# A change to a kernel

A Trainium2 kernel in Tile. Each change is traced through the code before it is run; then its result is given, and at the end why.

## The inputs

From the reference program:

~~~python
D_MODEL = 1024
BATCH = 1
SEQ = 256
DEPTH = 1
ATTN_HEADS = 6
ATTN_HEAD_DIM = 64
ATTN_WIDTH = ATTN_HEADS * ATTN_HEAD_DIM
MOBA_BLOCK = 256
MOBA_TOPK = 3
MOBA_QUERY_CHUNK = 64
SSD_HEADS = 6
SSD_HEAD_DIM = 64
SSD_WIDTH = SSD_HEADS * SSD_HEAD_DIM
SSD_GROUPS = 2
SSD_STATE = 128
SSD_CONV = 4
SSD_CHUNK = 128
XBC_WIDTH = SSD_WIDTH + 2 * SSD_GROUPS * SSD_STATE
POOL_WINDOWS = (2, 4, 8, 16)
POOL_GROUPS = len(POOL_WINDOWS)
POOL_GROUP_DIM = 64
POOL_WIDTH = POOL_GROUPS * POOL_GROUP_DIM
MIX_WIDTH = ATTN_WIDTH + SSD_WIDTH + POOL_WIDTH
IN_PROJ_WIDTH = 3 * ATTN_WIDTH + SSD_WIDTH + XBC_WIDTH + SSD_HEADS + POOL_WIDTH
FFN_HIDDEN = ((8 * D_MODEL // 3 + 255) // 256) * 256
NORM_EPS = 1e-6
NEG_INF = -1e30
CTX_LEN = 256
GRID_W = 64
N_HEADS = 8
HEAD_DIM = 64
D_ATTN = N_HEADS * 2 * HEAD_DIM
D_HYENA = D_MODEL
SHORT_CONV = 3
FILTER_EMB = 33
FILTER_ORDER = 64
DECAY_TARGET = 1e-2
FAST_DECAY_PCT = 0.3
SLOW_DECAY_PCT = 1.5
D_FF = 2816
ROPE_THETA = 10000.0
def setup_inputs(seed=0):
    out = dict(first_inputs(seed))
    for name, value in second_inputs(seed + 1).items():
        if name != "x":
            out[name + "_2"] = value
    return out
def setup_inputs(seed=0):
    import zlib
    import numpy as np
    out = dict(_drawn_inputs(seed))
    spreads = {}
    factors = {'conv_b': 3.688,
     'b_ada_2': 3.528,
     'norm_g_2': 4.758,
     'hy_conv_b_2': 8.0,
     'filt_b1_2': 6.502,
     'filt_b2_2': 5.885,
     'filt_b3_2': 4.794,
     'filt_freq_2': 8.0,
     'lambda_k1_2': 8.0,
     'subln_g_2': 8.0}
    for name, (base, spread) in spreads.items():
        noise = np.random.default_rng([zlib.crc32(name.encode()), seed]).standard_normal(out[name].shape)
        drawn = base * np.exp(spread * noise) if base else spread * noise
        out[name] = jnp.asarray(drawn.astype(out[name].dtype))
    for name, factor in factors.items():
        out[name] = (out[name] * factor).astype(out[name].dtype)
    return out
~~~

## The kernel

This version passes the check below. Parts that the changes do not touch are left out, as marked.

~~~python
import math
from contextlib import ExitStack
import numpy as np
import concourse.bass as bass
import concourse.tile as tile
import concourse.bacc as bacc
from concourse import mybir
from concourse.bass_utils import run_bass_kernel_spmd
F32 = mybir.dt.float32
F32R = mybir.dt.float32r
I32 = mybir.dt.int32
AF = mybir.ActivationFunctionType
OP = mybir.AluOpType
AX = mybir.AxisListType
T = 256
DM = 1024
HID1 = 2816
HID2 = 2816
# ... lines 19 to 25 left out
def groups_of(npairs, per):
    out = []
    i = 0
    while i < npairs:
        n = min(per, npairs - i)
        out.append((i, n))
# ... lines 32 to 40 left out
PARAMS = Cols()
for _name, _n in (("norm_ffn", 8), ("norm_g", 48), ("b_ada", 72),
# ... lines 43 to 49 left out
def rows(v):
    v = np.asarray(v).reshape(1, -1)
    return np.broadcast_to(v, (128, v.shape[1]))
def pad128(v):
    out = np.zeros((128, 1), np.float32)
    out[:v.shape[0], 0] = v
    return out
def kblocks(w):
    k, n = w.shape
    return w.reshape(k // 128, 128, n).transpose(1, 0, 2)
def chunked(w, width=CHUNK):
    k, n = w.shape
    return np.ascontiguousarray(
        w.reshape(k // 128, 128, n // width, width).transpose(2, 1, 0, 3))
def wide(w):
    k, n = w.shape
    return np.ascontiguousarray(
        w.reshape(2, k // 256, 128, n // 512, 512).transpose(3, 0, 2, 1, 4))
def down_groups(w, groups):
    return np.concatenate([wide(w[p0 * 256:(p0 + n) * 256]).reshape(-1) for p0, n in groups])
CAT_ORDER = (4, 5, 6, 7, 3, 0, 1, 2)
GRP1 = groups_of(HID1 // 256, 4)
GRP2 = groups_of(HID2 // 256, 4)
def const_tables():
# ... lines 74 to 83 left out
    for g, w in enumerate((2, 4, 8, 16)):
# ... lines 85 to 122 left out
    lo = math.log(1e-2) / 1.5
    hi = math.log(1e-2) / 0.3
    sd = np.arange(DM - 1, dtype=f32) / f32(DM - 1)
    deltas = np.concatenate([f32(lo) * (f32(1) - sd) + f32(hi) * sd, [f32(hi)]]).astype(f32)
    arg = (-tl[:, None] * np.abs(deltas)[None, :]).astype(f32)
    dec = np.exp(arg.astype(np.float64)).astype(f32)
    t["decay"] = dec[even_odd].reshape(2, 128, DM).transpose(1, 0, 2)
    return {k: np.ascontiguousarray(v.astype(np.float32)) for k, v in t.items()}
def prep(i):
    a = {}
    g = {k: np.asarray(v) for k, v in i.items()}
    a["x"] = g["x"].reshape(2, 128, DM)
    a["ctx"] = g["ctx_2"].reshape(2, 128, DM)
    a["gmix"] = np.ascontiguousarray(cols(g["norm_mix"]))
    a["gfin"] = g["norm_final"].reshape(1, DM)
    p = {
        "norm_ffn": cols(g["norm_ffn"]),
# ... lines 140 to 161 left out
    a["w_out"] = wide(g["w_out"][0].reshape(8, 128, DM)[list(CAT_ORDER)].reshape(DM, DM))
    a["w_gu"] = chunked(g["w_gate_up"][0])
    a["w_dn"] = down_groups(g["w_down"][0], GRP1)
    a["w_ada"] = np.ascontiguousarray(g["w_ada_2"][0].T.reshape(72, 128, DM))
    for s in range(2):
        a[f"w_fi{s}"] = chunked(g["w_ff_in_2"][0, s])
        a[f"w_fo{s}"] = down_groups(g["w_ff_out_2"][0, s], GRP2)
# ... lines 169 to 175 left out
    a["fw4"] = np.ascontiguousarray(np.concatenate([g["filt_w4_2"][0][:, :DM], g["filt_w4_2"][0][:, DM:]], axis=0))
    a.update(const_tables())
    return a
def body(ctx, tc, A, out, dbg=None):
    nc = tc.nc
    V, S, P, PE = nc.vector, nc.scalar, nc.gpsimd, nc.tensor
    dbg = dbg or {}
    cst = ctx.enter_context(tc.tile_pool(name="cst", bufs=1))
    wp = ctx.enter_context(tc.tile_pool(name="wp", bufs=1))
# ... lines 185 to 188 left out
    def view(t, shape):
        n = 1
        for d_ in shape[1:]:
            n *= d_
        v = t[0:shape[0], 0:n]
        if len(shape) == 3:
            v = v.rearrange("p (a b) -> p a b", a=shape[1])
        elif len(shape) == 4:
            v = v.rearrange("p (a b c) -> p a b c", a=shape[1], b=shape[2])
        elif len(shape) == 5:
            v = v.rearrange("p (a b c d) -> p a b c d", a=shape[1], b=shape[2], c=shape[3])
        return v
    def new(pool, cap, shape, dt, name, tag, bufs):
        return view(pool.tile([128, cap], dt, name=name, tag=tag, bufs=bufs), shape)
    def s8(name, shape, dt=F32):
        return new(big, 2048, shape, dt, name, "s8", NB8)
    def t2(name, shape, dt=F32):
# ... lines 206 to 213 stand in the diff
        return new(tmp, 16, shape, F32, name, "tiny", 16)
    def mm_ps(name, shape):
        return new(psp, 512, shape, F32, name, "mm", 4)
    def sm_ps(name, shape):
        return new(psp, 512, shape, F32, name, "sm", 4)
    def show(name, ap):
        if name in dbg:
            nc.sync.dma_start(dbg[name], ap)
    def f(ap):
        return ap.bitcast(F32)
    x = s8("x", [128, 2, DM])
    ident = cst.tile([128, 128], F32, name="ident")
    prm = cst.tile([128, PARAMS.n], F32, name="prm")
    gmix = cst.tile([128, 8], F32, name="gmix")
    for tb in range(2):
# ... lines 229 to 233 left out
    def pc(name, j=0, n=1):
        o, _ = PARAMS.at[name]
        return prm[:, o + j:o + j + n]
    ones = cst.tile([128, 128], F32, name="ones")
    V.memset(ones, 1.0)
    def split(src, hi, lo, eng=None):
        S.copy(hi, src)
        (eng or V).tensor_tensor(lo, src, f(hi), op=OP.subtract)
    def chunk(src, kb, w, eng=None, parts=2, apart=False):
        raw = new(wp, 2048, [128, kb, w], F32, "raw", "raw", 3)
        h0 = (kb + 1) // 2
        halves_ = ((0, h0), (h0, kb))
        if parts == 2:
            nc.sync.dma_start(raw, src)
        else:
            for a, b in halves_:
                nc.sync.dma_start(raw[:, a:b], src[:, a:b])
        his, los = [], []
        for (a, b), eng in zip(halves_, eng if isinstance(eng, tuple) else (eng, eng)):
            if not apart:
                hi = new(wp, 1024, [128, b - a, w], F32R, "whi", "whi", 4)
                lo = new(wp, 1024, [128, b - a, w], F32R, "wlo", "wlo", 4)
            elif a == 0:
                whole = [s8("wbig", [128, kb, w], F32R) for _ in range(2)]
            if apart:
                hi, lo = (t[:, a:b] for t in whole)
            n = 2 * (b - a) // parts
            for c in range(0, b - a, n):
                split(raw[:, a + c:a + c + n], hi[:, c:c + n], lo[:, c:c + n], eng)
            his.append(hi)
            los.append(lo)
        def get(k, c0, c1):
            i, kk = (0, k) if k < h0 else (1, k - h0)
            return his[i][:, kk, c0:c1], los[i][:, kk, c0:c1]
        return get
    def flat(name, off, kb, w=CHUNK):
        src = A[name]
# ... lines 271 to 274 left out
        PE.matmul(ps, wh, xh, start=first, stop=False)
        PE.matmul(ps, wh, xl, start=False, stop=False)
        return PE.matmul(ps, wl, xh, start=False, stop=last)
    def fm_block(ps, get, c0, hh, hl, ks):
        for n, k in enumerate(ks):
            mm = mm3(ps, get(k, c0, c0 + 128), (hh(k), hl(k)), n == 0, n == len(ks) - 1)
        return mm
    def fm_pair(items, hh, hl, ks):
        for n, k in enumerate(ks):
            for ps, get, c0 in items:
                mm3(ps, get(k, c0, c0 + 128), (hh(k), hl(k)), n == 0, n == len(ks) - 1)
    def tm_block(ps, get, w, hh, hl, tb, ks):
        t0 = tb * 128
        for n, k in enumerate(ks):
            wh, wl = get(k, 0, w)
            xh, xl = hh(k)[:, t0:t0 + 128], hl(k)[:, t0:t0 + 128]
            PE.matmul(ps, xh, wh, start=n == 0, stop=False)
            PE.matmul(ps, xh, wl, start=False, stop=False)
            PE.matmul(ps, xl, wh, start=False, stop=n == len(ks) - 1)
    def wide_part(ps, get, hh, hl, tb, k0, n, first, last):
        t0 = tb * 128
        for i in range(n):
            wh, wl = get(i, 0, 512)
            xh, xl = hh(k0 + i)[:, t0:t0 + 128], hl(k0 + i)[:, t0:t0 + 128]
# ... lines 299 to 301 left out
    def kb_of(t):
        return lambda k: t[:, k, :]
    def rsqrt(y, m, n):
# ... lines 305 to 308 left out
        for _ in range(3):
# ... lines 310 to 312 left out
    def sumsq(dst, src, eng=None):
        n = src.shape[-1]
        jk = new(tmp, 512, [128, n], F32, "jq", "t2", 6) if n <= 512 else wada("jq", [128, n])
        if eng is V:
# ... lines 317 to 319 left out
    def rstd(parts, scale=None):
        k = parts.shape[1]
        m = tiny("m", [128, k])
        mh = tiny("mh", [128, k])
        y = tiny("y", [128, k])
        h = tiny("h", [128, k])
        col = [slice(j, j + 1) for j in range(k)]
        if scale is None:
            for j, c in enumerate(col):
                V.tensor_scalar(m[:, c], parts[:, j, 0:1], parts[:, j, 1:2], EPS * DM, op0=OP.add, op1=OP.add)
        else:
            for j, c in enumerate(col):
                V.tensor_scalar(m[:, c], parts[:, j, 0:1], parts[:, j, 1:2], scale[:, c], op0=OP.add, op1=OP.mult)
            for j, c in enumerate(col):
                V.tensor_scalar(m[:, c], m[:, c], scale[:, c], EPS * DM, op0=OP.mult, op1=OP.add)
        V.tensor_scalar(y.bitcast(I32), m.bitcast(I32), -0.5, 1597463007.0 + 5 * 2 ** 23, op0=OP.mult, op1=OP.add)
        V.tensor_scalar(mh, m, -0.5 / DM, None, op0=OP.mult)
        for _ in range(3):
            for c in col:
                V.scalar_tensor_tensor(h[:, c], y[:, c], y[:, c], mh[:, c], op0=OP.mult, op1=OP.mult)
            for c in col:
                V.scalar_tensor_tensor(y[:, c], h[:, c], 1.5, y[:, c], op0=OP.add, op1=OP.mult)
        return y
    def by_token(src, r, share=()):
        xn = s8("xn", [128, 2, DM])
        for tb in range(2):
            for c in range(2):
                cs = slice(c * 512, c * 512 + 512)
                if tb == 1 and c in share:
                    V.tensor_scalar(xn[:, tb, cs], src[:, tb, cs], r[tb], None, op0=OP.mult)
                else:
# ... lines 351 to 358 stand in the diff
                V.tensor_scalar(xn[:, cs], src[:, cs], r, None, op0=OP.mult)
            else:
                S.activation(xn[:, cs], src[:, cs], AF.Copy, scale=r)
        return xn
    def halves(r):
        return [r[:, tb:tb + 1] for tb in range(2)]
    def turn(src, p, ps=None, tbs=(0, 1)):
        if ps is None:
            ps = sm_ps("tr", [128, 2, T])
        for i in range(2):
            b = 2 * p + i
            for tb in tbs:
                PE.transpose(ps[:, i, tb * 128:tb * 128 + 128], src[:, tb, b * 128:b * 128 + 128], ident)
        return ps
    def scaled(ps, p, gcol, shift, hi, lo):
        if shift is None:
            for i in range(2):
                S.activation(hi(2 * p + i), ps[:, i], AF.Copy, scale=gcol(2 * p + i))
                V.scalar_tensor_tensor(lo(2 * p + i), ps[:, i], gcol(2 * p + i), f(hi(2 * p + i)),
                                       op0=OP.mult, op1=OP.subtract)
            return
        t = t2("nt", [128, 2, T])
        for i in range(2):
            b = 2 * p + i
            S.activation(t[:, i], ps[:, i], AF.Identity, bias=shift(b), scale=gcol(b))
            V.tensor_copy(hi(b), t[:, i])
            V.tensor_tensor(lo(b), t[:, i], f(hi(b)), op=OP.subtract)
# ... lines 386 to 412 stand in the diff
        nc.sync.dma_start(dst, bass.AP(tensor=grows.tensor, offset=grows.offset + i * DM, ap=[[0, 128], [1, DM]]))
    def bcast_tok(r):
        ps = sm_ps("rb", [128, T])
        for j in range(2):
            b = t1("rbc", [128, 128])
            V.tensor_copy(b, r[:, j:j + 1].to_broadcast([128, 128]))
            PE.matmul(ps[:, j * 128:j * 128 + 128], b, ident, start=True, stop=True)
        return ps
    def pair_new(nm):
        return s8(nm + "h", [128, 8, T], F32R), s8(nm + "l", [128, 8, T], F32R)
    def wada(name, shape):
        return new(tmp, DM, shape, F32, name, "wada", 3)
    hh, hl = pair_new("hx")
    K8 = list(range(8))
    HH, HL = kb_of(hh), kb_of(hl)
    get0 = chunk(A["w_in"][0], 8, 256, parts=4)
# ... lines 429 to 431 left out
    for tb in range(2):
        for c in range(2):
            sumsq(sq0[:, tb, c:c + 1], x[:, tb, c * 512:c * 512 + 512], V if tb else None)
    r0 = rstd(sq0)
# ... lines 436 to 438 left out
    cc = s8("cc", [128, 2, DM])
    mod = cst.tile([128, 72], F32, name="mod")
    modc = cst.tile([128, 40], F32, name="modc")
    def ada(j0, j1):
        for c in range(j0, j1):
            w = wada("wada", [128, DM])
            nc.sync.dma_start(w, A["w_ada"][c])
            if c < 40:
                jk = wada("jk", [128, DM])
                V.scalar_tensor_tensor(jk, w, 1.0, cc[:, 1], op0=OP.mult, op1=OP.mult, accum_out=modc[:, c:c + 1])
            V.scalar_tensor_tensor(w, w, 1.0, cc[:, 0], op0=OP.mult, op1=OP.mult, accum_out=mod[:, c:c + 1])
    kscr = nc.dram_tensor("kscr", [128, 4, DM], F32, kind="Internal").ap()
    fs = cst.tile([128, 8], F32, name="fsum")
    def hyena_filter():
# ... lines 453 to 464 left out
        for l in range(3):
# ... lines 466 to 470 left out
            V.tensor_scalar(y, ps, pc(("fb1", "fb2", "fb3")[l])[0:M_], pc("ffreq")[0:M_], op0=OP.add, op1=OP.mult)
            n = t1("fn", [M_, T])
            V.tensor_scalar(n, y, 1.0 / (2 * math.pi), MAGIC, op0=OP.mult, op1=OP.add)
            V.tensor_scalar(n, n, MAGIC, None, op0=OP.subtract)
# ... lines 475 to 481 left out
        fwt = s8("fwt", [128, 2048])
        fw4 = fwt[:, 0:DM]
        tf = fwt[:, DM:DM + 512].rearrange("p (a b) -> p a b", a=4)
# ... lines 485 to 487 left out
        for hf in range(2):
            cs = slice(hf * 512, hf * 512 + 512)
            fsd = s8("fsd", [128, 2, 2, 512])
            fab = []
            for tb in range(2):
                dec = t2("dec", [128, 512])
# ... lines 494 to 498 left out
                a = t2("fa", [128, 512])
# ... lines 500 to 504 left out
                V.tensor_tensor(fsd[:, 1, tb], a, dec, op=OP.subtract)
# ... lines 506 to 508 left out
                fab.append(a)
# ... lines 510 to 518 left out
            fsds.append(fsd)
            yield
        for hf, fsd in enumerate(fsds):
            cs = slice(hf * 512, hf * 512 + 512)
            for i in range(2):
                parts = []
                for par in (i, 1 - i):
                    ps = sm_ps("ks", [128, 512])
                    PE.matmul(ps, tf[:, 2 * par + i], fsd[:, i, par], start=True, stop=True)
                    kt = t2("kt", [128, 512])
                    S.copy(kt, ps)
                    parts.append(kt)
                ks = t2("kt", [128, 512])
                P.tensor_tensor(ks, parts[0], parts[1], op=OP.add)
                P.tensor_tensor(parts[0], parts[0], parts[1], op=OP.subtract)
                for m, k_ in enumerate((ks, parts[0])):
                    nc.sync.dma_start(kscr[:, 2 * i + m, cs], k_)
                yield
    filt = hyena_filter()
    next(filt)
    xc = s8("xc", [128, 7, T])
    qk1 = s8("qk1", [128, 6, T])
    vz1 = s8("vz1", [128, 6 * T])
    v1 = vz1[:, 0:768].rearrange("p (b c) -> p b c", b=2)
    z1 = vz1[:, 768:1536].rearrange("p (b c) -> p b c", b=3)
    plm = s8("plm", [128, 3, 2, 16 + T])
# ... lines 545 to 547 left out
    def evac_win(ps, items):
        for j, (nm, i) in enumerate(items):
            src = ps[j]
            if nm == "xbc":
# ... lines 552 to 555 left out
                S.activation(t, src, AF.Identity, bias=pc("conv_b", i), scale=pc("conv_w", 3 * 7 + i))
                for k in range(3):
                    d = 3 - k
                    V.scalar_tensor_tensor(t[:, d:], src[:, :T - d], pc("conv_w", k * 7 + i), t[:, d:],
                                           op0=OP.mult, op1=OP.add)
                S.activation(xc[:, i], t, AF.Silu)
            elif nm == "q":
                V.scalar_tensor_tensor(qk1[:, i], src, 0.125, rb0, op0=OP.mult, op1=OP.mult)
            elif nm == "k":
                V.tensor_tensor(qk1[:, 3 + i], src, rb0, op=OP.mult)
            elif nm == "p":
# ... lines 567 to 571 left out
    def win_chunk(c):
        get = chunk(A["w_in"][c], 8, 256, (None, P if c in (1,2,3,4,5,6,7,8,) else None)) if c else get0
        if c == 0:
            ps = [mm_ps("win", [128, T]) for _ in range(2)]
            fm_pair([(ps[ob], get, ob * 128) for ob in range(2)], HH, HL, K8)
        else:
            ps = mm_ps("win", [128, 2, T])
            ps = [ps[:, ob] for ob in range(2)]
            for ob in range(2):
                mm = fm_block(ps[ob], get, ob * 128, HH, HL, K8)
            win_mm[c] = mm.ins
        evac_win(ps, WIN_BLOCKS[2 * c:2 * c + 2])
    def v_chunk(nm, w):
        getv = chunk(A[nm], 8, w, (None, P))
        ps = mm_ps("p" + nm, [128, 2, w])
        for tb in range(2):
            tm_block(ps[:, tb], getv, w, HH, HL, tb, K8)
# ... lines 589 to 597 left out
    next(filt)
    win_chunk(2)
    ps = v_chunk("w_v1", 134)
    nc.sync.dma_start(tri, A["tri"])
    nc.sync.dma_start(smask, A["smask"])
    for tb in range(2):
        S.activation(v1[:, tb, 256:384], ps[:, tb, 0:128], AF.Copy, scale=r0[:, tb:tb + 1])
        V.scalar_tensor_tensor(dtr[:, tb], ps[:, tb, 128:134], r0[:, tb:tb + 1], pc("dt_bias", 0, 6),
# ... lines 606 to 614 left out
    V.tensor_scalar(den, ab, 2.0, None, op0=OP.add)
    V.reciprocal(den, den)
    V.tensor_tensor(ab, ab, den, op=OP.mult)
    s2_ = tiny("s2", [128, 2, 6])
    V.tensor_tensor(s2_, ab, ab, op=OP.mult)
# ... lines 620 to 623 left out
    V.scalar_tensor_tensor(pol, pol, 2.0, ab, op0=OP.add, op1=OP.mult)
    dt = tiny("dt", [128, 2, 6])
    V.scalar_tensor_tensor(dt, dtr, 0.0, pol, op0=OP.max, op1=OP.add)
    dta = tiny("dta", [128, 2, 6])
    V.scalar_tensor_tensor(dta, dt, -1.0, bc6(al), op0=OP.mult, op1=OP.mult)
    ps = sm_ps("acu", [128, 2, 6])
# ... lines 630 to 634 left out
    ps = sm_ps("tot", [128, 6])
    PE.matmul(ps, ones, dta[:, 0], start=True, stop=True)
    dend = tiny("dend", [128, 6])
    V.tensor_tensor(dend, ps, acum[:, 0], op=OP.subtract)
    S.activation(dend, dend, AF.Exp)
    ssb = s8("ssb", [128, 2048])
# ... lines 641 to 645 left out
        ps = sm_ps("xT", [128, 6, 64])
# ... lines 647 to 650 left out
    ps = sm_ps("bT", [128, 2, 128])
# ... lines 652 to 655 left out
    ps = sm_ps("stt", [128, 6, 64])
# ... lines 657 to 660 left out
    ps = sm_ps("G", [128, 4, 128])
# ... lines 662 to 666 left out
    def ssd_decay(h):
# ... lines 668 to 673 left out
        M = t2("M", [128, 3, 128])
        S.activation(M[:, 2], psa[:, 1], AF.Exp)
        for c in range(2):
            V.scalar_tensor_tensor(M[:, c], psa[:, c], acum[:, c, h:h + 1], smask, op0=OP.subtract, op1=OP.add)
# ... lines 678 to 682 left out
    for b in range(3):
        psy = sm_ps("psy", [128, T])
        for hh_ in range(2):
# ... lines 686 to 689 left out
            M = Ms.pop(h)
# ... lines 691 to 693 left out
        V.scalar_tensor_tensor(xc[:, b], xc[:, b], pc("d_skip", b), psy, op0=OP.mult, op1=OP.add)
    next(filt)
    win_chunk(5)
    next(filt)
    csrc = A["cc"]
    nc.sync.dma_start(cc, bass.AP(tensor=csrc.tensor, offset=csrc.offset, ap=[[0, 128], [DM, 2], [1, DM]]))
# ... lines 700 to 714 left out
    ps = sm_ps("gst", [128, 2, 2])
    for tb in range(2):
# ... lines 717 to 723 left out
    for tb in range(2):
        RB = t2("RB", [128, 2, 192])
        V.tensor_copy(RB, r[:, tb, :, None].to_broadcast([128, 2, 192]))
        rbs.append(RB.rearrange("p a b -> p (a b)"))
    for b in range(3):
        ps = sm_ps("rbg", [128, T])
        for tb in range(2):
            PE.matmul(ps[:, tb * 128:tb * 128 + 128], rbs[tb][:, b * 128:b * 128 + 128], ident, start=True, stop=True)
        t = t1("nt", [128, T])
        V.scalar_tensor_tensor(t, ys[:, b], pc("ssd_norm", b), ps, op0=OP.mult, op1=OP.mult)
        split(t, ch[:, 3 + b], cl[:, 3 + b])
    pinv = t2("pinv", [128, 2, T])
# ... lines 736 to 742 left out
    P.tensor_tensor(A0[:, :, D], pl[:, :, D], pl[:, :, sh(1)], op=OP.add)
    P.tensor_tensor(A1[64:128, 0, D], A0[64:128, 0, D], A0[64:128, 0, sh(2)], op=OP.add)
    P.tensor_tensor(A1[:, 1, D], A0[:, 1, D], A0[:, 1, sh(2)], op=OP.add)
    P.tensor_copy(A1[0:64, 0, D], A0[0:64, 0, D])
    P.tensor_tensor(A0[:, 1, D], A1[:, 1, D], A1[:, 1, sh(4)], op=OP.add)
    P.tensor_tensor(A1[64:128, 1, D], A0[64:128, 1, D], A0[64:128, 1, sh(8)], op=OP.add)
    P.tensor_copy(A1[0:64, 1, D], A0[0:64, 1, D])
    P.tensor_tensor(A1[:, :, D], A1[:, :, D], pinv, op=OP.mult)
    P.tensor_tensor(A1[:, :, D], A1[:, :, D], pl[:, :, D], op=OP.subtract)
    for b in range(2):
        ps = sm_ps("pp", [128, T])
        PE.matmul(ps, pw[:, b], A1[:, b, D], start=True, stop=True)
        S.activation(ch[:, 6 + b], ps, AF.Copy, scale=pc("pool_scale", b))
        V.scalar_tensor_tensor(cl[:, 6 + b], ps, pc("pool_scale", b), f(ch[:, 6 + b]), op0=OP.mult, op1=OP.subtract)
    for c in (6, 7, 8):
        win_chunk(c)
    ps = v_chunk("w_v0", 256)
    for tb in range(2):
        S.activation(v1[:, tb, 0:256], ps[:, tb], AF.Copy, scale=r0[:, tb:tb + 1])
    def att_soft(h):
# ... lines 763 to 767 left out
        sm = t2("sm", [128, 3, 128])
        nm = tiny("nm", [128, 2])
        ssum = tiny("ssum", [128, 2])
        for i, (c0, c1) in enumerate(((1, 3), (0, 1))):
# ... lines 772 to 776 left out
        for i, (c0, c1) in enumerate(((1, 3), (0, 1))):
# ... lines 778 to 784 left out
    for b in range(3):
        po = sm_ps("po", [128, T])
        for hh_ in range(2):
# ... lines 788 to 791 left out
            next(filt, None)
            sm = Ps.pop(h)
# ... lines 794 to 796 left out
            PT = t2("PT", [128, 3, 128])
            S.copy(PT, pt)
            PE.matmul(po[o:o + 64, :], v1[:, 0, h * 64:h * 64 + 64], PT[:, 0:2].rearrange("p a c -> p (a c)"),
                      start=True, stop=False)
            PE.matmul(po[o:o + 64, 128:256], v1[:, 1, h * 64:h * 64 + 64], PT[:, 2], start=False, stop=True)
        split(po, ch[:, b], cl[:, b])
    show("cat_h", f(ch))
    show("cat_l", f(cl))
    CH, CL = (lambda i: ch[:, CAT_ORDER[i]]), (lambda i: cl[:, CAT_ORDER[i]])
    sq1 = tiny("sq1", [128, 2, 2])
    hh, hl = pair_new("hf")
    HFH, HFL = kb_of(hh), kb_of(hl)
    wps = {(c, tb): mm_ps("wo", [128, 512]) for c in range(2) for tb in range(2)}
    for c in range(2):
        get = chunk(A["w_out"][c, 0], 4, 512, P)
# ... lines 812 to 826 stand in the diff
            d = x[:, tb, c * 512:c * 512 + 512]
            V.tensor_tensor(d, d, wps[c, tb], op=OP.add)
            sumsq(sq1[:, tb, c:c + 1], d)
# ... lines 830 to 862 stand in the diff
        ga = chunk(A[wname][p], 8, 256)
        ua = chunk(A[wname][npairs + p], 8, 256)
        pg = [mm_ps("pg", [128, 512]) for _ in range(2)]
        pu = [mm_ps("pu", [128, 512]) for _ in range(2)]
        if p == 0:
            for s_ in (1, 0):
                cs = slice(s_ * T, s_ * T + T)
                SH, SL = (lambda k: jh(k)[:, cs]), (lambda k: jl(k)[:, cs])
                for ob in range(2):
                    fm_pair([(pg[ob][:, cs], ga, ob * 128), (pu[ob][:, cs], ua, ob * 128)], SH, SL, K8)
        else:
            for ps, get in ((pg, ga), (pu, ua)):
                for ob in range(2):
                    fm_block(ps[ob], get, ob * 128, jh, jl, K8)
        for ob in range(2):
            a = new(tmp, 512, [128, 512], F32, "sg", "sg", 2)
            S.activation(a, pg[ob], AF.Silu)
            ins = V.tensor_tensor(a, a, pu[ob], op=OP.mult)
            split(a, hid[q][:, 0, ob], hid[q][:, 1, ob])
        return ins
    def piece(wdn, off, n, c, half, eng=None):
        return chunk(flat(wdn, off + (2 * c + half) * n * 128 * 512, n, 512), n, 512, eng)
    def down(wdn, off, kb, streams, first, last, tail=False, eng=None, ahead={}):
        n = kb // 2
        def load(c, half, eng=None):
            return ahead.get((c, half)) or piece(wdn, off, n, c, half, eng)
        if tail:
            (h_, l_), sink = streams[0]
            ps = {(c, tb): mm_ps("pd", [128, 512]) for c in range(2) for tb in range(2)}
            for c in range(2):
                get = load(c, 0)
                for tb in range(2):
                    wide_part(ps[c, tb], get, h_, l_, tb, 0, n, True, False)
            gets = [load(c, 1) for c in range(2)]
            for tb in range(2):
                for c in range(2):
                    wide_part(ps[c, tb], gets[c], h_, l_, tb, n, n, False, True)
                    sink(ps[c, tb], c, tb, first, last)
            return
        for c in range(2):
            ps = {(i, tb): mm_ps("pd", [128, 512]) for i in range(len(streams)) for tb in range(2)}
            for half in range(2):
                get = load(c, half, eng if c == 1 else None)
                for i, ((h_, l_), sink) in enumerate(streams):
                    for tb in range(2):
# ... lines 908 to 919 stand in the diff
            acc = (lambda k: hid[k // 4][:, (k // 2) % 2, 0, k % 2], lambda k: hid[k // 4][:, (k // 2) % 2, 1, k % 2])
            last = gi == len(groups) - 1
            if last and hook:
                hook()
            down(wdn, off, 2 * n, [(acc, sink)], gi == 0, last, tail and last)
            off += 2 * n * 128 * DM
    ADA1 = (1, 1, 2, 1, 2, 1, 2, 1, 2, 1, 2)
    ADA2 = (5, 6, 6, 6, 6, 6, 6, 6, 6, 3, 0)
    acc_ = [0]
    def ada_next(n):
        j0, j1 = acc_[0], acc_[0] + n
        if n == 0:
            return
        ada(j0, j1)
        acc_[0] = j1
        V.tensor_tensor(mod[:, j0:j1], mod[:, j0:j1], pc("b_ada", j0, n), op=OP.add)
        if j0 < 40:
            j1 = min(j1, 40)
            V.tensor_tensor(modc[:, j0:j1], modc[:, j0:j1], pc("b_ada", j0, j1 - j0), op=OP.add)
    def a_col(nm, m_, sc_, g_):
        t = cst.tile([128, 8], F32, name=nm)
        V.scalar_tensor_tensor(t, m_[:, 8 * sc_:8 * sc_ + 8], 1.0, pc("norm_g", 8 * g_, 8), op0=OP.add, op1=OP.mult)
# ... lines 942 to 944 left out
    def g_col(nm, m_, k, g_, half):
        t = cst.tile([128, 8], F32, name=nm)
        V.scalar_tensor_tensor(t, m_[:, 8 * k:8 * k + 8], 0.5 if half else 1.0, pc("norm_g", 8 * g_, 8),
                               op0=OP.mult, op1=OP.mult)
        return t
    cx = s8("ctx", [128, 2, DM])
    for tb in range(2):
# ... lines 952 to 955 left out
    def ctx_norm():
        joint.extend(s8("j", [128, 4, 512], F32R) for _ in range(4))
        sq = tiny("sqc", [128, 2, 2])
        for tb in range(2):
            for c in range(2):
                sumsq(sq[:, tb, c:c + 1], cx[:, tb, c * 512:c * 512 + 512])
        to_features(by_token(cx, halves(rstd(sq))), a_col("Ac0", modc, 1, 0), sh_col(modc, 0), jpart(0, 1), jpart(1, 1))
    sq2, sq2g = tiny("sq2", [128, 2, 2]), tiny("sq2g", [128, 2, 2])
    fin = {}
    def sink1(ps, c, tb, first, last):
        cs = slice(c * 512, c * 512 + 512)
        d = x[:, tb, cs]
        V.tensor_tensor(d, d, ps, op=OP.add)
        if last:
            if not fin:
                fin["g"] = s8("gfin", [128, 2048])[:, 0:DM]
                src = A["gfin"]
                nc.sync.dma_start(fin["g"], bass.AP(tensor=src.tensor, offset=src.offset, ap=[[0, 128], [1, DM]]))
                fin["x"] = s8("xg", [128, 2, DM])
            g = fin["x"][:, tb, cs]
# ... lines 976 to 982 stand in the diff
    r1 = rstd(sq2)
    r12 = rstd(sq2g, r1)
    V.tensor_tensor(r12, r12, r1, op=OP.mult)
    to_features(by_token(xg, halves(r12), (0, 1)), a_col("Ax0", mod, 1, 0), sh_col(mod, 0), jpart(0, 0), jpart(1, 0))
    for tb in range(2):
        S.activation(x[:, tb], xg[:, tb], AF.Copy, scale=r1[:, tb:tb + 1])
    show("xs", x)
    def post_norm(acc, r, res, tb, to=None, sqn=None, eng=None):
        for c in range(2):
            cs = slice(c * 512, c * 512 + 512)
            d = res[:, tb, cs]
            V.scalar_tensor_tensor(d, acc[:, tb, cs], r, d, op0=OP.mult, op1=OP.add)
            if to is not None:
                nc.sync.dma_start(to[tb, :, cs], d)
            if sqn is not None:
# ... lines 998 to 1011 stand in the diff
        r = halves(rstd(sq))
        for tb in range(2):
            post_norm(acc, r[tb], res, tb, None, sqn)
        to_features(by_token(res, halves(rstd(sqn)), (0, 1)), acol, scol, kb_of(h_[0]), kb_of(h_[1]))
    def into_mixer(nm, acc, sq, res, m_):
        h_ = pair_new("hm" + nm)
        next_input(acc, sq, res, a_col("A2" + nm, m_, 4, 2), sh_col(m_, 3), h_)
        return h_
    def ff_stream(nm, row):
        acc = s8("fo" + nm, [128, 2, DM])
        sq = tiny("sqf", [128, 2, 2])
        def sink(ps, c, tb, first, last):
# ... lines 1024 to 1032 left out
        return acc, sq, sink
# ... lines 1034 to 1036 left out
    for gi, (p0, n) in enumerate(GRP2):
        last = gi == len(GRP2) - 1
        hid = [s8("hid", [128, 2, 2, 512], F32R) for _ in range(n)]
        for q in range(n):
            p = p0 + q
            ins = up_joint(lambda k: joint[k // 4][:, k % 4], lambda k: joint[2 + k // 4][:, k % 4],
                           "w_fi0", HID2 // 256, p, hid, q)
            with tc.issue_after(ins.ins):
                ada_next(ADA2[p])
                if p == 8:
                    grow.append(s8("grow", [128, 2, DM]))
                    row_of(grow[0][:, 0], g_col("cgx", mod, 2, 1, True), 0)
                    row_of(grow[0][:, 1], g_col("cgc", modc, 2, 1, True), 1)
        hids = [tuple((lambda k, i=i, s_=s_: hid[k // 2][:, i, k % 2, s_ * T:s_ * T + T]) for i in range(2))
                for s_ in range(2)]
        kb = 2 * n
        if not last:
            down("w_fo0", off, kb, [(hids[0], sx[2]), (hids[1], sc_[2])], gi == 0, False)
            off += kb * 128 * DM
            continue
# ... lines 1057 to 1059 left out
        down("w_fo0", off, kb, [(hids[1], sc_[2])], False, True, eng=P, ahead=ahead)
# ... lines 1061 to 1063 left out
    (hh, hl), (hch, hcl) = hx, hc
    HH, HL, CHH, CHL = kb_of(hh), kb_of(hl), kb_of(hch), kb_of(hcl)
# ... lines 1066 to 1075 left out
    V.tensor_scalar(nlam, nlam, LAM_INIT, None, op0=OP.subtract)
    sg = cst.tile([128, 128], F32, name="sg8")
    V.tensor_scalar(sg, pc("subln", 0, 128), 1.0 - LAM_INIT, None, op0=OP.mult)
    def rotate(dst, ps, scale, eng):
        w = wada("rot", [128, 2, 2, T])
        src, sw = w[:, 0], w[:, 1]
        if scale is None:
            S.copy(src, ps)
        else:
            S.mul(src, ps, scale)
        V.stream_shuffle(sw, src, [(i + 16) % 32 for i in range(32)])
        eng.tensor_tensor(sw, sw, rope[:, None, 1, :].to_broadcast([128, 2, T]), op=OP.mult)
        eng.tensor_tensor(src, src, rope[:, None, 0, :].to_broadcast([128, 2, T]), op=OP.mult)
        eng.tensor_tensor(dst, src, sw, op=OP.add)
    qf = s8("qf", [128, 8, T])
    for c in range(4):
        get = chunk(A["w_in2"][12 + c], 8, 256)
        ps = mm_ps("pq", [128, 2, T])
        for ob in range(2):
            fm_block(ps[:, ob], get, ob * 128, HH, HL, K8)
        rotate(qf[:, 2 * c:2 * c + 2], ps, 0.125, P)
    LOW, HIGH = slice(0, 64), slice(64, 128)
    def proj_kv(c):
        kk = s8("kk", [128, 2, 2, 2 * T], F32R)
        get = chunk(A["w_in2"][16 + c], 8, 256)
        def stack(src, c0):
            d0, d1 = kk[:, 0, :, c0:c0 + T], kk[:, 1, :, c0:c0 + T]
            S.copy(d0[LOW], src[LOW])
            V.tensor_tensor(d0[HIGH], src[LOW], f(d0[LOW]), op=OP.subtract)
            S.copy(d1[HIGH], src[HIGH])
            V.tensor_tensor(d1[LOW], src[HIGH], f(d1[HIGH]), op=OP.subtract)
        ps = mm_ps("pk", [128, 2, T])
        for ob in range(2):
            fm_block(ps[:, ob], get, ob * 128, HH, HL, K8)
        r_ = t2("kr", [128, 2, T])
        rotate(r_, ps, None, V)
        stack(r_, 0)
        ps = mm_ps("pkc", [128, 2, T])
        for ob in range(2):
            fm_block(ps[:, ob], get, ob * 128, CHH, CHL, K8)
        stack(ps, T)
        qq = s8("qq", [128, 2048], F32R)[:, 0:1536].rearrange("p (a b c) -> p a b c", a=3, b=2)
        src = qf[:, 2 * c:2 * c + 2]
# ... lines 1119 to 1122 left out
        V.tensor_tensor(qq[LOW, 2], src[LOW], f(qq[LOW, 0]), op=OP.subtract)
        V.tensor_tensor(qq[HIGH, 2], src[HIGH], f(qq[HIGH, 1]), op=OP.subtract)
        vv = wada("vc", [128, 2, 2, 256])
        get = chunk(A["w_in2"][20 + c], 8, 256)
        for i, (a, b) in enumerate(((HH, HL), (CHH, CHL))):
            ps = mm_ps("pv", [128, 2, 256])
            for tb in range(2):
                tm_block(ps[:, tb], get, 256, a, b, tb, K8)
# ... lines 1131 to 1133 left out
    def diff_soft(kk, qq, hh_, qb):
# ... lines 1135 to 1138 left out
        for mp in range(2):
# ... lines 1140 to 1144 left out
            e = t2("e", [128, 512])
            S.activation(e, sc, AF.Exp, bias=nm[:, mp:mp + 1], accum_out=sm2[:, mp:mp + 1])
            pts.append(e)
# ... lines 1148 to 1153 left out
    def flush(n):
        while len(waiting) > n:
            waiting.pop(0)()
    def heads(c, kk, qq, vv):
        ss = tiny("ss", [128, 4])
        o = t2("o", [128, 2, 2, 128])
        todo = [(h, qb) for h in range(2) for qb in range(2)]
        soft = {todo[0]: diff_soft(kk, qq, *todo[0])}
# ... lines 1162 to 1168 left out
        def finish():
            V.tensor_scalar(ss, ss, 1.0 / 128, EPS, op0=OP.mult, op1=OP.add)
            rr = tiny("rr", [128, 4])
            rsqrt(rr, ss, 4)
            ps = sm_ps("oT", [128, 2, T])
            for h, qb in todo:
                V.scalar_tensor_tensor(o[:, h, qb], o[:, h, qb], rr[:, 2 * h + qb:2 * h + qb + 1], sg,
                                       op0=OP.mult, op1=OP.mult)
                PE.transpose(ps[:, h, qb * 128:qb * 128 + 128], o[:, h, qb], ident)
            split(ps, oh[:, 2 * c:2 * c + 2], ol[:, 2 * c:2 * c + 2])
        for n, (h, qb) in enumerate(todo):
            if n + 1 < len(todo):
                soft[todo[n + 1]] = diff_soft(kk, qq, *todo[n + 1])
            p = soft.pop((h, qb))
# ... lines 1183 to 1188 left out
            waiting.append(lambda h=h, qb=qb, PT=PT: values(h, qb, PT))
        flush(LAG2)
        waiting.append(finish)
# ... lines 1192 to 1196 left out
    u = s8("u", [128, 8, T])
    x0 = s8("x0", [128, 8, T])
    def conv3(dst, src, blk):
        S.activation(dst, src, AF.Identity, bias=pc("hy_b", blk), scale=pc("hy_w", 24 + blk))
        V.scalar_tensor_tensor(dst[:, 1:], src[:, :T - 1], pc("hy_w", blk), dst[:, 1:], op0=OP.mult, op1=OP.add)
        V.scalar_tensor_tensor(dst[:, :T - 1], src[:, 1:], pc("hy_w", 48 + blk), dst[:, :T - 1],
                               op0=OP.mult, op1=OP.add)
    def hy_chunk(c):
        get = chunk(A["w_in2"][c], 8, 256)
        ps = mm_ps("pz", [128, 2, T])
        for ob in range(2):
            fm_block(ps[:, ob], get, ob * 128, HH, HL, K8)
        return ps
    for c in range(4):
        ps = hy_chunk(4 + c)
        for ob in range(2):
            conv3(u[:, 2 * c + ob], ps[:, ob], 8 + 2 * c + ob)
        ps = hy_chunk(8 + c)
        v_ = t2("hv", [128, 2, T])
        for ob in range(2):
            conv3(v_[:, ob], ps[:, ob], 16 + 2 * c + ob)
        V.tensor_tensor(u[:, 2 * c:2 * c + 2], u[:, 2 * c:2 * c + 2], v_, op=OP.mult)
    tb8 = wada("tb8", [128, DM])
# ... lines 1220 to 1225 left out
    def conv_time(qc):
        ps = sm_ps("uTp", [128, 2, 2, 128])
# ... lines 1228 to 1230 left out
        uTs[qc] = t2("uT", [128, 2, 256])
        S.copy(uTs[qc].rearrange("p a (b c) -> p a b c", b=2), ps)
        for blk in (2 * qc, 2 * qc + 1):
            P.tensor_scalar(u[:, blk], u[:, blk], pc("hy_bias", blk), None, op0=OP.mult)
    def conv_freq(qc):
        uT = uTs.pop(qc)
# ... lines 1237 to 1243 left out
        ta = t2("ta", [128, 2, 256])
        S.copy(ta, pa)
        wsp = s8("wsp", [128, 2, 4, 256]).rearrange("p x (a b) c -> p x a b c", a=2)
        w, sp = wsp[:, 0], wsp[:, 1]
        for m, op in enumerate((OP.add, OP.subtract)):
            V.tensor_tensor(w[:, :, m], ta, pb, op=op)
        tb_ = t2("tb", [128, 2, 256])
        tc_ = t2("tc", [128, 2, 256])
        V.tensor_tensor(ta, w[:, 0], KA, op=OP.mult)
        P.tensor_tensor(tb_, w[:, 1], KB, op=OP.mult)
        V.tensor_tensor(ta, ta, tb_, op=OP.subtract)
        P.tensor_tensor(tc_, w[:, 0], KB, op=OP.mult)
        V.tensor_tensor(tb_, w[:, 1], KA, op=OP.mult)
        V.tensor_tensor(tb_, tb_, tc_, op=OP.add)
        for i, y in enumerate((ta, tb_)):
            for m, op in ((i, OP.add), (1 - i, OP.subtract)):
                V.tensor_tensor(sp[:, m, i], y[:, 0], y[:, 1], op=op)
        sps[qc] = sp
    def conv_back(qc):
        sp = sps.pop(qc)
        for c in range(2):
# ... lines 1265 to 1274 left out
            split(t, yh[:, blk], yl[:, blk])
    STAGES = {0: ((0, 0), ), 1: ((1, 0), ), 3: ((2, 0), (0, 1), ), 4: ((1, 1), ), 6: ((2, 1), (0, 2), ), 7: ((1, 2), ), 9: ((2, 2), (0, 3), ), 10: ((1, 3), ), 12: ((2, 3), )}
    done = [0]
    def between():
        for stage, qc in STAGES.get(done[0], ()):
            (conv_time, conv_freq, conv_back)[stage](qc)
        done[0] += 1
    for c in range(4):
        ps = hy_chunk(c)
        for ob in range(2):
            conv3(x0[:, 2 * c + ob], ps[:, ob], 2 * c + ob)
# ... lines 1286 to 1290 left out
    def gate(nm, base):
        th = s8(nm, [128, 8, T])
        for c in range(4):
            get = chunk(A["w_in2"][base + c], 8, 256)
            ps = mm_ps("pgt", [128, 2, T])
            for ob in range(2):
                fm_block(ps[:, ob], get, ob * 128, HH, HL, K8)
            S.activation(th[:, 2 * c:2 * c + 2], ps, AF.Tanh, scale=0.5)
# ... lines 1299 to 1301 left out
    for c in range(4):
        get = chunk(A["w_da"][c], 8, 256)
        ps = mm_ps("pda", [128, 2, T])
        for ob in range(2):
            fm_block(ps[:, ob], get, ob * 128, kb_of(oh), kb_of(ol), K8)
        d = thd[:, 2 * c:2 * c + 2]
        V.scalar_tensor_tensor(d, d, 1.0, ps, op0=OP.add, op1=OP.mult)
# ... lines 1309 to 1313 left out
    rows_ = s8("rows", [128, 2, DM])
# ... lines 1315 to 1317 left out
    for c in range(4):
        get = chunk(A["w_hy"][c], 8, 256)
        ps = mm_ps("phy", [128, 2, T])
        for ob in range(2):
            fm_block(ps[:, ob], get, ob * 128, kb_of(yh), kb_of(yl), K8)
        d = th[1][:, 2 * c:2 * c + 2]
        V.scalar_tensor_tensor(d, d, 1.0, ps, op0=OP.add, op1=OP.mult)
        V.tensor_tensor(d, d, th[0][:, 2 * c:2 * c + 2], op=OP.add)
        S.mul(mh_[:, 2 * c:2 * c + 2], d, 0.5)
        V.scalar_tensor_tensor(ml_[:, 2 * c:2 * c + 2], d, 0.5, f(mh_[:, 2 * c:2 * c + 2]),
                               op0=OP.mult, op1=OP.subtract)
    MH, ML = kb_of(mh_), kb_of(ml_)
    yo = s8("yo", [128, 2, DM])
    sqy = tiny("sqy", [128, 2, 2])
    gets = {(c, half): chunk(A["w_o"][c, half], 4, 512, None, 2, c == 1) for c in range(2) for half in range(2)}
    hh, hl = pair_new("h1")
    prep, stage = next_block(yo, sqy, x, a_col("Ax4", mod, 7, 4), sh_col(mod, 6), (hh, hl))
    for tb in range(2):
        for c in range(2):
            cs = slice(c * 512, c * 512 + 512)
            ps = mm_ps("pwo", [128, 512])
            for half in range(2):
                wide_part(ps, gets[c, half], MH, ML, tb, 4 * half, 4, half == 0, half == 1)
            sumsq(sqy[:, tb, c:c + 1], ps)
            V.tensor_tensor(yo[:, tb, cs], ps, mrow[:, cs], op=OP.mult)
        if tb == 0:
# ... lines 1344 to 1350 stand in the diff
def kernel(**inputs):
    arrays = prep(inputs)
    nc = bacc.Bacc("TRN2", target_bir_lowering=False, num_devices=1)
    A = {}
    feed = {}
    for k, v in arrays.items():
        nm = "in_" + k + "_dram"
        A[k] = nc.dram_tensor(nm, v.shape, F32, kind="ExternalInput").ap()
        feed[nm] = v
    out = nc.dram_tensor("out_0_dram", (2, 128, DM), F32, kind="ExternalOutput").ap()
    with tile.TileContext(nc) as tc, ExitStack() as ctx:
        body(ctx, tc, A, out)
    r = run_bass_kernel_spmd(nc, [feed], core_ids=[0])
    return np.asarray(r.results[0]["out_0_dram"]).reshape(1, T, DM)
~~~

## The check

Each version is built for the chip and then run in the instruction-level simulator with its race detector on. The run must end, and the outputs must be finite and agree with the reference within bounds. A version can fail by a data race, a semaphore race, a deadlock, NaN or inf, wrong values, a read of memory that it has not written, or a refusal by the build. The simulator fills memory that was never written with NaN and refuses most reads of bytes that still belong to an earlier tile. Tile gives a tile its slot at its first write; tiles of one tag take their slots in the order in which the code first writes them, while other ready work may be reordered; a deadlock over slots is found when the kernel is built.

## Change 1, to the kernel above

~~~diff
--- before.py
+++ after.py
@@ -206,8 +206,6 @@
         return new(tmp, 512, shape, dt, name, "t2", 6)
     def t1(name, shape, dt=F32):
         return new(tmp, 256, shape, dt, name, "t1", 6)
-    def t1024(name, shape):
-        return s8(name, [128, 2048])[:, 0:DM]
     def stat_acc(name):
         return new(tmp, 256, [128, T], F32, name, "stat", 1)
     def tiny(name, shape):
@@ -351,8 +349,7 @@
                     S.activation(xn[:, tb, cs], src[:, tb, cs], AF.Copy, scale=r[tb])
         return xn
     EV = ()
-    def token_block(src, r, share):
-        xn = t1024("xn", [128, DM])
+    def token_block(xn, src, r, share):
         for c in range(2):
             cs = slice(c * 512, c * 512 + 512)
             if c in share:
@@ -386,27 +383,30 @@
     def to_features(src, gcol, shift, hi, lo):
         for p in range(4):
             scaled(turn(src, p), p, gcol, shift, hi, lo)
-    def block_features(src, tb, gcol, shift, hi, lo):
+    def block_features(src, tb, gcol, shift, hi, lo, fill=None):
         ts = slice(tb * 128, tb * 128 + 128)
+        fill = fill or (lambda i: None)
+        fill(0)
         for q in range(2):
             ps = sm_ps("tr", [128, 4, 128])
             for i in range(4):
                 b = 4 * q + i
                 PE.transpose(ps[:, i], src[:, b * 128:b * 128 + 128], ident)
-            t = None if shift is None else t2("nt", [128, 4, 128])
+            t = t2("nt", [128, 4, 128])
             for i in range(4):
                 b = 4 * q + i
-                if shift is None:
-                    S.activation(hi(b)[:, ts], ps[:, i], AF.Copy, scale=gcol(b))
-                    V.scalar_tensor_tensor(lo(b)[:, ts], ps[:, i], gcol(b), f(hi(b)[:, ts]),
-                                           op0=OP.mult, op1=OP.subtract)
-                    continue
                 if i in EV:
-                    V.tensor_scalar(t[:, i], ps[:, i], gcol(b), shift(b), op0=OP.mult, op1=OP.add)
+                    if shift is None:
+                        V.tensor_scalar(t[:, i], ps[:, i], gcol(b), None, op0=OP.mult)
+                    else:
+                        V.tensor_scalar(t[:, i], ps[:, i], gcol(b), shift(b), op0=OP.mult, op1=OP.add)
+                elif shift is None:
+                    S.activation(t[:, i], ps[:, i], AF.Copy, scale=gcol(b))
                 else:
                     S.activation(t[:, i], ps[:, i], AF.Identity, bias=shift(b), scale=gcol(b))
                 V.tensor_copy(hi(b)[:, ts], t[:, i])
                 V.tensor_tensor(lo(b)[:, ts], t[:, i], f(hi(b)[:, ts]), op=OP.subtract)
+            fill(1 + q)
     grows = nc.dram_tensor("grows", [4, DM], F32, kind="Internal").ap()
     def row_of(dst, col, i):
         nc.sync.dma_start(bass.AP(tensor=grows.tensor, offset=grows.offset + i * DM, ap=[[1, 128], [128, 8]]), col)
@@ -812,15 +812,14 @@
         for tb in range(2):
             wide_part(wps[c, tb], get, CH, CL, tb, 0, 4, True, False)
     gets = [chunk(A["w_out"][c, 1], 4, 512, P) for c in range(2)]
-    xns = {}
+    xns = s8("xn", [128, 2, DM])
     def prep(tb):
-        xns[tb] = token_block(x[:, tb], rstd(sq1[:, tb:tb + 1]), (1,))
+        token_block(xns[:, tb], x[:, tb], rstd(sq1[:, tb:tb + 1]), (1,))
     def stage_ffn(tb):
         if tb:
             prep(tb)
-        for _ in range((0,4)[tb]):
-            next(filt, None)
-        block_features(xns[tb], tb, lambda b: pc("norm_ffn", b), None, HFH, HFL)
+        block_features(xns[:, tb], tb, lambda b: pc("norm_ffn", b), None, HFH, HFL,
+                       lambda i: [next(filt, None) for _ in range(((0,1,1), (0,1,1))[tb][i])])
     for tb in range(2):
         for c in range(2):
             wide_part(wps[c, tb], gets[c], CH, CL, tb, 4, 4, False, True)
@@ -830,33 +829,41 @@
         if tb == 0:
             prep(0)
     show("x1", x)
-    def up_single(h_, wname, npairs, p, hid, q, eng, stage):
-        SH, SL = h_
-        if p == 0:
-            stage(0)
-        ga = chunk(A[wname][p], 8, 256, eng if p == 0 else None)
-        ua = chunk(A[wname][npairs + p], 8, 256, eng if p == 0 else None)
-        pg = mm_ps("pg", [128, 2, T])
-        pu = mm_ps("pu", [128, 2, T])
-        if p == 0:
-            for tb in range(2):
-                if tb:
-                    stage(1)
-                for ps, get in ((pg, ga), (pu, ua)):
-                    tm_block(ps[:, tb], get, 256, SH, SL, tb, K8)
-        else:
-            for ps, get in ((pg, ga), (pu, ua)):
-                for ob in range(2):
-                    fm_block(ps[:, ob], get, ob * 128, SH, SL, K8)
+    def gated(pg, pu):
         a = new(tmp, 512, [128, 2, T], F32, "sg", "sg", 2)
         S.activation(a, pg, AF.Silu)
-        ins = V.tensor_tensor(a, a, pu, op=OP.mult)
-        if p == 0:
+        return a, V.tensor_tensor(a, a, pu, op=OP.mult)
+    def up_first(h_, wname, npairs, hid, stage, eng, big_):
+        todo = []
+        for q, (bg, bu) in enumerate(big_):
+            if q == 0:
+                stage(0)
+            todo.append((mm_ps("pg", [128, 2, T]), chunk(A[wname][q], 8, 256, eng, 2, bg)))
+            todo.append((mm_ps("pu", [128, 2, T]), chunk(A[wname][npairs + q], 8, 256, eng, 2, bu)))
+        for tb in range(2):
+            if tb:
+                stage(1)
+            for ps, get in todo:
+                tm_block(ps[:, tb], get, 256, *h_, tb, K8)
+        def finish(q):
+            a, _ = gated(todo[2 * q][0], todo[2 * q + 1][0])
             ps = sm_ps("hT", [128, 2, T])
             for tb in range(2):
                 for ob in range(2):
                     PE.transpose(ps[:, ob, tb * 128:tb * 128 + 128], a[:, tb, ob * 128:ob * 128 + 128], ident)
-            a = ps
+            split(ps, hid[q // 2][:, q % 2, 0], hid[q // 2][:, q % 2, 1])
+        return finish
+    def up_single(h_, wname, npairs, p, hid, q, before):
+        SH, SL = h_
+        ga = chunk(A[wname][p], 8, 256)
+        ua = chunk(A[wname][npairs + p], 8, 256)
+        pg = mm_ps("pg", [128, 2, T])
+        pu = mm_ps("pu", [128, 2, T])
+        for ps, get in ((pg, ga), (pu, ua)):
+            for ob in range(2):
+                fm_block(ps[:, ob], get, ob * 128, SH, SL, K8)
+            before()
+        a, ins = gated(pg, pu)
         split(a, hid[q // 2][:, q % 2, 0], hid[q // 2][:, q % 2, 1])
         return ins
     def up_joint(jh, jl, wname, npairs, p, hid, q):
@@ -908,12 +915,21 @@
                         wide_part(ps[i, tb], get, h_, l_, tb, half * n, n, half == 0, half == 1)
                         if half:
                             sink(ps[i, tb], c, tb, first, last)
-    def ffn_single(h_, wup, wdn, npairs, groups, sink, stage, each=None, hook=None, tail=False, eng=None):
+    def ffn_single(h_, wup, wdn, npairs, groups, sink, stage, big_, each=None, hook=None, tail=False, eng=None):
         off = 0
+        left = []
+        def before():
+            if left:
+                left.pop(0)()
         for gi, (p0, n) in enumerate(groups):
             hid = [s8("hid", [128, 2, 2, 2, T], F32R) for _ in range((n + 1) // 2)]
             for q in range(n):
-                ins = up_single(h_, wup, npairs, p0 + q, hid, q, eng, stage)
+                if p0 + q == 0:
+                    finish = up_first(h_, wup, npairs, hid, stage, eng, big_)
+                    left = [lambda q=q: finish(q) for q in range(len(big_))]
+                if p0 + q < len(big_):
+                    continue
+                ins = up_single(h_, wup, npairs, p0 + q, hid, q, before)
                 if each:
                     with tc.issue_after(ins.ins):
                         each(p0 + q)
@@ -976,7 +992,7 @@
             V.tensor_tensor(g, d, fin["g"][:, cs], op=OP.mult)
             sumsq(sq2[:, tb, c:c + 1], d)
             sumsq(sq2g[:, tb, c:c + 1], g)
-    ffn_single((HFH, HFL), "w_gu", "w_dn", HID1 // 256, GRP1, sink1, stage_ffn,
+    ffn_single((HFH, HFL), "w_gu", "w_dn", HID1 // 256, GRP1, sink1, stage_ffn, ((False, False), ),
                each=lambda p: ada_next(ADA1[p]), hook=ctx_norm)
     show("x2", x)
     xg = fin["x"]
@@ -998,14 +1014,14 @@
                 sumsq(sqn[:, tb, c:c + 1], d, eng)
     def next_block(acc, sq, res, acol, scol, h_):
         sqn = tiny("sqn", [128, 2, 2])
-        xn = {}
+        xn = s8("xn", [128, 2, DM])
         def prep(tb):
             post_norm(acc, rstd(sq[:, tb:tb + 1]), res, tb, None, sqn, (V, None)[tb])
-            xn[tb] = token_block(res[:, tb], rstd(sqn[:, tb:tb + 1]), (0,))
+            token_block(xn[:, tb], res[:, tb], rstd(sqn[:, tb:tb + 1]), (0,))
         def stage(tb):
             if tb:
                 prep(tb)
-            block_features(xn[tb], tb, acol, scol, kb_of(h_[0]), kb_of(h_[1]))
+            block_features(xn[:, tb], tb, acol, scol, kb_of(h_[0]), kb_of(h_[1]))
         return prep, stage
     def next_input(acc, sq, res, acol, scol, h_):
         sqn = tiny("sqn", [128, 2, 2])
@@ -1344,7 +1360,7 @@
             prep(0)
     show("xs2", x)
     acc, sq, sink = ff_stream("x", lambda: frow)
-    ffn_single((kb_of(hh), kb_of(hl)), "w_fi1", "w_fo1", HID2 // 256, GRP2, sink, stage, tail=True, eng=P)
+    ffn_single((kb_of(hh), kb_of(hl)), "w_fi1", "w_fo1", HID2 // 256, GRP2, sink, stage, ((False, False), ), tail=True, eng=P)
     r = [rstd(sq[:, tb:tb + 1]) for tb in range(2)]
     for tb in range(2):
         post_norm(acc, r[tb], x, tb, out)
~~~

### Trace

**Step 1. Hunks in order.**
- `t1024` goes; it made an s8 tile of 2048 columns and returned half of it.
- `token_block` now takes its destination `xn` instead of making one.
- `block_features` gains `fill`, always makes a t2 tile `nt` (512 columns), and on `shift is None` goes through it.
- FFN prologue: `xns` becomes one s8 tile [128, 2, DM]; the `next(filt, None)` calls move into `fill`.
- `up_single` loses its `p == 0` path. New `gated` and `up_first` take it over; `up_first` uses tags mm, sm, sg, raw, whi and wlo.
- `ffn_single` gains `big_`, `left`, `before` and a `continue`.
- The `w_gu` and `w_fi1` calls pass `((False, False), )`.
- `next_block`: one s8 tile `xn` instead of two.

**Step 2. The shared `xn` tile.** `xns[:, tb]` of a [128, 2, 1024] view is [128, 1024], and `xn[:, cs]` takes two 512-column halves. Is every column that the transposes read written first? `prep(0)` runs `token_block(xns[:, 0], ...)` for c = 0 and 1, one through V and the other through S, and `stage_ffn(0)` reads only `xns[:, 0]`. `stage_ffn(1)` calls `prep(1)` before its features. The halves are disjoint. One tile is made where two were; it lives until the transposes of tb = 1, after which nothing names it. Closed by `if tb: prep(tb)`. `next_block` has the same shape and closes the same way.

**Step 3. `block_features`.** With `shift is None`, S writes `t[:, i]` = ps times gcol, V copies that to hi, and V subtracts f(hi) from `t[:, i]` into lo. PSUM is read only by S, in fp32, and the two inputs of the subtract are both SBUF views that start at partition 0. `EV = ()`, so the `tensor_scalar` branches never run. For q = 0 the blocks are 0..3, for q = 1 they are 4..7; each is written into columns `ts`. Legal and complete. The value hi + lo still stands for gcol times the transpose.

**Step 4. Filter steps.** Old count: 0 for tb = 0 and 4 for tb = 1. New: (0,1,1) and (0,1,1), so 2 + 2 = 4. Could a filter step hold sm banks that the transposes need? The printed second half of the generator takes two `ks` sm tiles, each evacuated by `S.copy(kt, ps)`, and three t2 `kt` tiles that are added, subtracted and stored within the step. They depend on `fsd`, not on `xns` or `nt`, so no circle of slots runs back. Which yields remain by then lies partly in left-out lines; the total of four is unchanged.

**Step 5. `up_first` by hand.** `big_` has one entry, so q = 0 only. `stage(0)`, then pg0 with `chunk(..., eng, 2, False)` and pu0 likewise. Weights: two whi and two wlo per chunk, four of each in all, equal to the 4 buffers. For tb = 0 each `tm_block` fills `ps[:, 0]`; then `stage(1)`; then `ps[:, 1]`. `*h_` unpacks two lambdas, as `tm_block(ps, get, w, hh, hl, tb, ks)` wants. `raw[:, a + c:...]` is unaltered with `apart` False. The start flag at tb = 1 clears bits in the bank, yet the group of tb = 0 is finished by then, so its data stay, as the Trainium skill's PSUM page says that only bits are cleared.

**Step 6. The deferred finish.** For p = 1, chunks ga1 and ua1 take whi slots freed by the last matmuls of p = 0, which stand earlier on the tensor queue. pg1 and pu1 take mm slots: pg0, pu0, pg1, pu1 make 4 of 4. `before()` after the pg1 blocks pops `finish(0)`: silu and multiply read pg0 and pu0, four transposes fill one sm bank, and `split` writes `hid[0][:, 0, 0]` and `[:, 0, 1]`. That frees two mm slots before p = 2. The second `before()` finds `left` empty. `down` comes after p = 3, so every part of `hid` is written. No circle here.

**Step 7. What the `continue` skips.** In the loop:
`if p0 + q < len(big_): continue`
stands ahead of
`if each: with tc.issue_after(ins.ins): each(p0 + q)`.
Formerly `each(0)` ran after the first `up_single`. Does anything else call `ada_next` for p = 0? `up_first` and `finish` do not, and no hunk edits `ADA1`. The first FFN passes `each=lambda p: ada_next(ADA1[p])` with `ADA1 = (1, 1, 2, 1, 2, 1, 2, 1, 2, 1, 2)`. There are 2816/256 = 11 pairs, so p = 0..10, and the sum is 16. Without index 0 it is 15.

**Step 8. Columns written.** `acc_` starts at 0 and advances by n: after p = 1 it is 1, p = 2 gives 3, p = 3 gives 4, p = 6 gives 9, p = 9 gives 13, p = 10 gives 15. `ada(j0, j1)` writes `mod[:, c:c + 1]` and `modc[:, c:c + 1]` for columns 0..14 only.

**Step 9. Who reads column 15.** In the last group, after p = 10, `hook()` runs `ctx_norm`, with `a_col("Ac0", modc, 1, 0)`. That reads `m_[:, 8 * sc_:8 * sc_ + 8]` = `modc[:, 8:16]`. Column 15 has had no writer yet: its first is the first `ada_next(ADA2[0])` in the later GRP2 loop, traced after this read. `mod` and `modc` are `cst.tile` with no memset in the printed lines, and `ada_next` adds the bias only to `[j0:j1]`. Does a left-out line fill it? The printed counter begins at 0 and its schedule sums to 16 and then 56, 72 in all, which leaves no place for another filler. The suspicion stands.

**Step 10. Further effects.** `a_col("Ax0", mod, 1, 0)` reads `mod[:, 8:16]` with the same hole. The ADA2 trips now end at 71 of 72, so column 71 of `mod` is never written at all. If that read were let through, the NaN fill would pass through `Ac0` column 7 into feature block 7 of `joint`, and from there into everything downstream.

**Step 11. Weighing.** Slots, banks and operands of the rewritten path hold. The lost `each(0)` is certain on every schedule, since it removes an instruction. First met is the vector read of `modc[:, 15]`, memory never written. The forecast is a read of unwritten memory, with NaN on the way as the nearest other name for it.

Verdict before the run: it reads memory that it has not written, or goes out of bounds (chance of passing: 3 in 100).

### Result

The version read memory that it had not written, or went out of bounds.

~~~text
RuntimeError: Attempt to read data for sbuf tensor modc_176 (id: 32) accessed memory that's partially uninitialized
~~~

## Trying a fix

Steps 7 to 9 already found this fault: the `continue` skips `each(0)`, so the schedule fills 15 columns instead of 16. The message names `modc`, the tensor whose column 15 `a_col("Ac0", modc, 1, 0)` reads unwritten. Its 176 and 32 are a name suffix and an id.

~~~diff
--- before.py
+++ after.py
@@ -929,4 +929,6 @@
                     left = [lambda q=q: finish(q) for q in range(len(big_))]
                 if p0 + q < len(big_):
+                    if each:
+                        each(p0 + q)
                     continue
                 ins = up_single(h_, wup, npairs, p0 + q, hid, q, before)
~~~

Calling `each(0)` before the `continue` makes the counts 16 and 56 again, so `modc[:, 8:16]` and column 71 of `mod` are filled before use. The call no longer stands under `tc.issue_after`, but it takes only two wada tiles of 3 slots and depends on `cc`, not on the deferred `finish(0)`. The second call passes no `each`. The main risk is a fault of slots or values in the rewritten staging that the build error hid. Chance of passing: 88 in 100.

The patched version passed the check.

The run confirms that `each(0)` before the `continue` suffices for the check; the patched version was not run on a chip. The try speaks of a build error, but the failure was a refused read of memory, not a refusal by the build. The patch cures the fault and keeps the change whole. It gives up `tc.issue_after` for pair 0, so nothing ties that `ada_next` call's vector work behind `gated`'s multiply. Another place to mend, not run, is `finish`, which could call `each(q)` under the instruction that `gated` returns if `each` were handed to `up_first`.

## Why change 1 failed

The rule comes from the code: in the printed lines `acc_` advances only in `ada_next`, which the first FFN calls only through `each`. `ctx_norm` needs columns 0 to 15, and with the printed `ADA1` that takes the call of each of the 11 pairs, whichever function does the pair's matmuls. That the read reported is the `Ac0` one is likely, since the message names no instruction. A chip would be harmed (not run): `Ac0` and `Ax0` would take column 15 from bytes that no printed line had written. Before the change the pair loop of `ffn_single` had no `continue` and called `each`, where one was given, for every pair.

The trace in hindsight. Steps 7 to 9 decided it, and they hold. Step 4 rested in part on the filter's left-out yields. Step 9's claim that no left-out line fills the column was an inference from the schedule; the message, which names `modc` but no column, and the patched run bear it out. The second hole, column 71 of `mod` in step 10, is absent from the patched version, where the counts again come to 72.

To carry over. When a change moves the first trip of a loop into its own function and adds a `continue`, list every side job of the loop body that the skip passes over, and recount any running counter those jobs advance before its first reader.
